# A change to a kernel

A Trainium2 kernel in Tile for eight cores. Each change is traced through the code before it is run; then its result is given, and at the end why.

## The inputs

From the reference program:

~~~python
D_MODEL = 2048
BATCH = 1
SEQ = 256
DEPTH = 1
HEAD_DIM = 128
A_Q_HEADS = 8
A_KV_HEADS = 2
A_GROUP = A_Q_HEADS // A_KV_HEADS
A_HALF_WINDOW = 128
A_BLOCK = 128
B_PATTERNS = ((128, 1), (512, 4), (2048, 16))
B_N_GROUPS = len(B_PATTERNS)
B_HEADS_PER_GROUP = 4
B_HEADS = B_N_GROUPS * B_HEADS_PER_GROUP
B_BLOCK = 64
N_BUCKETS = 32
MAX_DISTANCE = 1024
N_BIAS_HEADS = A_Q_HEADS + B_HEADS
A_Q_W = A_Q_HEADS * HEAD_DIM
A_KV_W = A_KV_HEADS * HEAD_DIM
B_W = B_HEADS * HEAD_DIM
B_OUT_W = B_HEADS_PER_GROUP * HEAD_DIM
IN_PROJ_W = A_Q_W + 2 * A_KV_W + 3 * B_W + 2 * D_MODEL
D_FF = 11 * D_MODEL // 4
CONV_WIDTH = 3
PLE_DIM = 256
RMS_EPS = 1e-6
NEG_INF = -1e30
kernel_name = "hybrid_gated_window_dilated_encoder"
_drawn_inputs = setup_float32
def setup_float32(seed: int = 0) -> dict:
    key = jax.random.key(0)
    ks = jax.random.split(key, 20)
    f32 = jnp.float32
    def nrm(k, shape, scale):
        return jax.random.normal(k, shape, f32) * scale
    def gain(k, shape):
        return 1.0 + 0.05 * jax.random.normal(k, shape, f32)
    return {
        "x": nrm(ks[0], (BATCH, SEQ, D_MODEL), 1.0),
        "p": nrm(ks[1], (DEPTH, BATCH, SEQ, PLE_DIM), 1.0),
        "rel_bias_table": nrm(ks[2], (N_BUCKETS, N_BIAS_HEADS), 0.5),
        "attn_norm": gain(ks[3], (DEPTH, D_MODEL)),
        "w_in": nrm(ks[4], (DEPTH, D_MODEL, IN_PROJ_W), D_MODEL ** -0.5),
        "sink_a": nrm(ks[5], (DEPTH, A_Q_HEADS), 0.5),
        "w_branch_a": nrm(ks[6], (DEPTH, A_Q_W, D_MODEL), A_Q_W ** -0.5),
        "w_branch_b": nrm(ks[7], (DEPTH, B_OUT_W, D_MODEL), B_OUT_W ** -0.5),
        "w_out": nrm(ks[8], (DEPTH, D_MODEL, D_MODEL), D_MODEL ** -0.5),
        "ffn_norm": gain(ks[9], (DEPTH, D_MODEL)),
        "w_ffn_gate": nrm(ks[10], (DEPTH, D_MODEL, D_FF), D_MODEL ** -0.5),
        "w_ffn_up": nrm(ks[11], (DEPTH, D_MODEL, D_FF), D_MODEL ** -0.5),
        "conv_w": nrm(ks[12], (DEPTH, CONV_WIDTH, D_FF), CONV_WIDTH ** -0.5),
        "conv_b": nrm(ks[13], (DEPTH, D_FF), 0.02),
        "w_ffn_down": nrm(ks[14], (DEPTH, D_FF, D_MODEL), D_FF ** -0.5),
        "ple_norm": gain(ks[15], (DEPTH, D_MODEL)),
        "w_ple_gate": nrm(ks[16], (DEPTH, D_MODEL, D_MODEL), D_MODEL ** -0.5),
        "w_ple_proj": nrm(ks[17], (DEPTH, PLE_DIM, D_MODEL), PLE_DIM ** -0.5),
        "final_norm": gain(ks[18], (D_MODEL,)),
    }
def setup_float32(seed=0):
    import zlib
    import numpy as np
    out = dict(_drawn_inputs(seed))
    spreads = {}
    factors = {'attn_norm': 6.223, 'sink_a': 8.0, 'conv_b': 25.226, 'ple_norm': 54.928, 'ffn_norm': 6.725}
    for name, (base, spread) in spreads.items():
        noise = np.random.default_rng([zlib.crc32(name.encode()), seed]).standard_normal(out[name].shape)
        drawn = base * np.exp(spread * noise) if base else spread * noise
        out[name] = __import__('jax').numpy.asarray(drawn.astype(out[name].dtype))
    for name, factor in factors.items():
        out[name] = (out[name] * factor).astype(out[name].dtype)
    return out
def setup_inputs():
    return {k: jnp.asarray(v).astype(jnp.bfloat16) for k, v in setup_float32(0).items()}
~~~

## The kernel

This version passes the check below. Parts that the changes do not touch are left out, as marked.

~~~python
import math
from contextlib import ExitStack
import ml_dtypes
import numpy as np
import concourse.bass as bass
from concourse import mybir
from concourse.kernels.custom_comms.operand import DstId, remote_transfer
from concourse.libnrt import (
    PhysicalAddress,
    get_dma_mask_from_physical,
    logical_to_physical_core_id,
)
from concourse.masks import make_identity
BF = mybir.dt.bfloat16
F16 = mybir.dt.float16
F32 = mybir.dt.float32
ACT = mybir.ActivationFunctionType
ALU = mybir.AluOpType
AX = mybir.AxisListType
ENG = mybir.EngineType
EPS = 1e-6
NEG = -1e30
QK = 128 ** -0.25
def input_shard_spec():
    c = ("core_a", "core_b", "hbm")
    col3 = (None, None, c)
    return {
        "w_branch_a": col3,
        "w_branch_b": col3,
# ... lines 30 to 41 left out
def _bucket(d):
    n = abs(d)
    side = 16 if d > 0 else 0
    if n < 8:
        return side + n
    nf = np.float32(n)
    large = 8 + int(
        np.float32(np.log(np.float32(nf / np.float32(8))))
        / np.float32(math.log(1024 / 8))
        * np.float32(8)
    )
    return side + min(large, 15)
def _bias_basis():
    oh = np.zeros((36, 516), np.float32)
    for i in range(511):
        d = i - 255
        oh[_bucket(d), i] = 1.0
        ok = (abs(d) <= 128, abs(d) <= 64, d % 4 == 0 and abs(d) <= 256, d % 16 == 0)
        for kind in range(4):
            oh[32 + kind, i] = 0.0 if ok[kind] else NEG
    oh[32:36, 512:516] = np.eye(4)
    return oh.astype(ml_dtypes.bfloat16)
def _chip_phys(arm):
    first = arm.logical - arm.logical % 8
    return [logical_to_physical_core_id(first + r, arm.node_id_4, trn_type="TRN2") for r in range(8)]
def _engines(ps, pd, taken, n):
    free = get_dma_mask_from_physical(ps, pd) & ~taken
    mine = [e for e in range(16) if free >> e & 1][:n]
    assert len(mine) == n
    return sum(1 << e for e in mine)
def kernel(tc, ins, outs):
    nc = tc.nc
    PE, VE, SE, GP, SP = nc.tensor, nc.vector, nc.scalar, nc.gpsimd, nc.sync
    G = [list(range(8))]
    pid = nc.partition_id()
    jh = nc.snap(pid // 2)
    hf = nc.snap(pid % 2)
    qd = nc.snap(pid // 4)
    mb = nc.snap(pid % 4)
# ... lines 81 to 89 left out
    ]
    basis_d = nc.inline_tensor(_bias_basis())
    brow_d = nc.dram_tensor("bias_rows", [4, 512], BF)
    with ExitStack() as es:
        cst = es.enter_context(tc.sbuf_pool(name="cst", bufs=1))
        wp = es.enter_context(tc.sbuf_pool(name="wp", bufs=1))
        rx = es.enter_context(tc.sbuf_pool(name="rx", bufs=1))
        wk = es.enter_context(tc.sbuf_pool(name="wk", bufs=1))
        ov_p = es.enter_context(tc.sbuf_pool(name="ovp", bufs=1))
        ph_p = es.enter_context(tc.sbuf_pool(name="php", bufs=1))
        KB = 1024
        cur = [0, 0]
        def early(shape, dt, name, late=0):
            n = int(np.prod(shape[1:])) * (2 if dt in (BF, F16) else 4)
            n = (n + 31) // 32 * 32
            t = ph_p.tile(shape, dt, name=name, offset=cur[late])
            cur[late] += n
            return t
        def lateT(shape, dt, name):
            return early(shape, dt, name, 1)
        ps = es.enter_context(tc.psum_pool(name="ps", bufs=1))
        def mmt(shape=(128, 256), dt=F32):
            return ps.tile(list(shape), dt, name="mm", tag="mm", bufs=6)
        def tpt(shape, dt):
            return ps.tile(list(shape), dt, name="tp", tag="tp", bufs=2)
        rkb = rx.tile([128, 3, 256], F16, name="rkb")
        rqb = rx.tile([128, 3, 128], F16, name="rqb")
        rvb = rx.tile([128, 3, 256], F16, name="rvb")
        rka = rx.tile([128, 256], F16, name="rka")
        rva = rx.tile([128, 256], F16, name="rva")
        rqa = rx.tile([128, 256], F16, name="rqa")
        e1b = rx.tile([128, 8, 128], F16, name="e1b")
        e1a = rx.tile([128, 8, 256], F16, name="e1a")
        e2 = [rx.tile([128, 8, 256], BF, name=f"e2_{i}") for i in range(2)]
        e3 = [rx.tile([128, 8, 256], BF, name=f"e3_{i}") for i in range(2)]
        e3s = rx.tile([128, 2, 8], F32, name="e3s")
        ea = [rx.tile([128, 8, 256], BF, name=f"ea_{i}") for i in range(5)]
        eah = rx.tile([64, 8, 256], BF, name="eah")
        e5 = e3
        e5s = rx.tile([128, 2, 8], F32, name="e5s")
        e6 = e2
        e6s = rx.tile([128, 24], F32, name="e6s")
        shared = [rkb, rqb, rvb, rka, rva, rqa, e1b, e1a, *e2, *e3, e3s, *ea, eah, e5s, e6s]
        es.enter_context(tc.manual_schedule(engines={ENG.PE, ENG.Activation, ENG.DVE, ENG.Pool, ENG.SP}))
        cc = es.enter_context(
            tc.collective(replica_groups=G, shared_outs=[t[:] for t in shared], sems=42)
        )
        free_sems = list(cc.sems)
        def bcast(dst, src):
            s = free_sems.pop(0)
            inc = cc.remote_dma_broadcast_einops(dst, src, remote_sem=s, repeat="R p f -> S p R f")
            cc.wait_inc(s, inc, acquire=[dst])
        def half(t):
            return slice(t * 128, (t + 1) * 128)
        stream = []
        depth = [3]
        def after(d, inst, why):
            tc.add_manual_dep(
                d.ins,
                inst.ins.name,
                mybir.DependencyInfo(mybir.DependencyClass.Sync, mybir.DependencyReason.DATA),
                reason=why,
            )
        def wload(dst, src, free=False, hold=None):
            d = SP.dma_start(out=dst, in_=src)
            if not free:
                after(d, stream[-depth[0]], "bounded weight stream")
            if hold is not None:
                after(d, hold, "behind an exchange")
            stream.append(d)
        x_in = ins["x"][0]
        xs = early([128, 2, 2048], BF, "xs")
        xv = x_in.rearrange("(t p) d -> p t d", p=128)
        warm = ph_p.tile([128, 512], F16, name="warm", offset=28 * KB)
        VE.memset(warm[:], 0.0)
        warm1 = cst.tile([128, 1], F32, name="warm1")
        VE.memset(warm1[:], 0.0)
        SE.activation(out=warm1[:], in_=warm1[:], func=ACT.Exp)
        for t in range(2):
            for h in range(2):
                SP.dma_start(out=xs[:, t, h * 1024:(h + 1) * 1024], in_=xv[:, t, h * 1024:(h + 1) * 1024])
        w_in = ins["w_in"][0].rearrange("(k p) n -> p k n", p=128)
        wu = [ov_p.tile([128, 16, 256], BF, name=f"wu{i}", offset=i * 8 * KB) for i in range(3)]
        def load_unit(i, n, h, free):
            k = slice(16 // n * h, 16 // n * (h + 1))
            wload(wu[i][:, k, :], w_in[:, k, bass.ds(offs[i], 256)], free)
        vec = cst.tile([16, 128], BF, name="vec")
        SP.dma_start(out=vec[0:16, :], in_=ins["attn_norm"][0].rearrange("(a b) -> a b", b=128))
        load_unit(0, 2, 0, True)
        load_unit(0, 2, 1, True)
        tbf = cst.tile([32, 20], BF, name="tbf")
        SP.dma_start(out=tbf[:], in_=ins["rel_bias_table"][:, :])
        basis = cst.tile([36, 516], BF, name="basis")
        SP.dma_start(out=basis[:], in_=basis_d[:])
        load_unit(1, 2, 0, True)
        load_unit(1, 2, 1, True)
        snk = cst.tile([128, 8], BF, name="snk")
        SP.dma_start(out=snk[:], in_=ins["sink_a"][0].partition_broadcast(128))
        ident = cst.tile([128, 128], BF, name="ident")
        make_identity(nc, ident[:])
        identh = cst.tile([128, 128], F16, name="identh")
        GP.tensor_copy(out=identh[:], in_=ident[:])
        mhalf = cst.tile([128, 2], F32, name="mhalf")
        GP.memset(mhalf[:], -0.5)
        cinv = cst.tile([128, 2, 16], F32, name="cinv")
        GP.memset(cinv[:, 0, :], 1.0 / 2048)
        GP.memset(cinv[:, 1, :], 4.0 / 2048)
        flip = cst.tile([128, 128], BF, name="flip")
        GP.memset(flip[:], 0.0)
        GP.affine_select(out=flip[:], in_=flip[:], compare_op=ALU.not_equal, fill=1.0, base=-127, pattern=[[1, 128]], channel_multiplier=1)
        identf = cst.tile([128, 128], F32, name="identf")
        make_identity(nc, identf[:])
        onesf = cst.tile([128, 128], F32, name="onesf")
        GP.memset(onesf[:], 1.0)
        ones1 = cst.tile([128, 1], BF, name="ones1")
        GP.memset(ones1[:], 1.0)
        wps = mmt([128, 512])
        for i in range(13):
            PE.matmul(wps[:], lhsT=warm[:, 0:128], rhs=warm[:], start=True, stop=True)
        def rstd_of(ms, name):
            r = wk.tile([128, ms.shape[1]], F32, name=name + "_r")
            GP.tensor_tensor(out=r[:], in0=ms, in1=mhalf[:, 0:ms.shape[1]], op=ALU.pow)
            return r
        def mean_sq(parts, name, four=0):
            n = parts.shape[1]
            ms = wk.tile([128, 1], F32, name=name + "_ms")
            pj = wk.tile([128, n], F32, name=name + "_pj")
            VE.tensor_tensor_reduce(out=pj[:], in0=parts, in1=cinv[:, four, 0:n], scale=1.0, scalar=EPS * (4 if four else 1), op0=ALU.mult, op1=ALU.add, accum_out=ms[:])
            return ms
        xT = early([128, 16, 256], F16, "xT")
        junk = [ph_p.tile([128, 1024], BF, name=f"junk{i}", offset=(24 + 2 * i) * KB) for i in range(2)]
        ssq0 = [wk.tile([128, 3], F32, name=f"ssq0{t}") for t in range(2)]
        def stat(t, c0, c1, col, eng):
            src = xs[:, t, c0:c1]
            if eng is SE:
                SE.activation(out=junk[0][:, 0:c1 - c0], in_=src, func=ACT.Square, accum_out=ssq0[t][:, col:col + 1])
            else:
                VE.tensor_tensor_reduce(out=junk[1][:, 0:c1 - c0], in0=src, in1=src, scale=1.0, scalar=0.0, op0=ALU.mult, op1=ALU.add, accum_out=ssq0[t][:, col:col + 1])
        stat(0, 0, 1024, 0, SE)
        stat(0, 1024, 1568, 1, VE)
        stat(0, 1568, 2048, 2, SE)
        r0 = [rstd_of(mean_sq(ssq0[0][:], "r00")[:], "r00")]
        stat(1, 0, 832, 0, VE)
        stat(1, 832, 1024, 1, SE)
        def scale_x(t, c, eng):
            cs = slice(c * 1024, (c + 1) * 1024)
            eng.tensor_scalar(out=xs[:, t, cs].bitcast(F16), in0=xs[:, t, cs], scalar1=r0[t][:], scalar2=None, op0=ALU.mult)
        stat(1, 1024, 2048, 2, SE)
        scale_x(0, 0, VE)
        scale_x(0, 1, VE)
        vps = tpt([128, 16], BF)
        gv = cst.tile([128, 16], F32, name="gv")
        PE.transpose(vps[:], vec[0:16, :], ident[0:16, 0:16])
        VE.tensor_copy(out=gv[:], in_=vps[:])
        r0.append(rstd_of(mean_sq(ssq0[1][:], "r01")[:], "r01"))
        def x_cols(t, k0, n, eng):
            tp = mmt([128, n, 128], F16)
            for k in range(k0, k0 + n):
                PE.transpose(tp[:, k - k0, :], xs[:, t, k * 128:(k + 1) * 128].bitcast(F16), identh[:])
            if eng is VE:
                VE.tensor_tensor(out=xT[:, k0:k0 + n, half(t)], in0=tp[:], in1=gv[:, k0:k0 + n].unsqueeze(2).to_broadcast([128, n, 128]), op=ALU.mult)
            else:
                for k in range(k0, k0 + n):
                    SE.activation(out=xT[:, k, half(t)], in_=tp[:, k - k0, :], func=ACT.Copy, scale=gv[:, k:k + 1])
        for k0, n, eng in ((0, 5, VE), (5, 3, SE), (8, 4, VE), (12, 4, SE)):
            x_cols(0, k0, n, eng)
        for c in range(2):
            scale_x(1, c, VE)
        tb = cst.tile([36, 4], BF, name="tb")
        GP.tensor_copy(out=tb[0:32, 0:1], in_=tbf[:, bass.ds(pid, 1)])
        for g in range(3):
            GP.tensor_copy(out=tb[0:32, 1 + g:2 + g], in_=tbf[:, bass.ds(jh + (8 + 4 * g), 1)])
        GP.tensor_copy(out=tb[32:36, :], in_=basis[32:36, 512:516])
        brow = cst.tile([4, 512], BF, name="brow")
        snkc = cst.tile([128, 1], F32, name="snkc")
        GP.tensor_copy(out=snkc[:], in_=snk[:, bass.ds(pid, 1)])
        def bias_rows():
            bps = mmt([4, 512])
            PE.matmul(bps[:], lhsT=tb[:], rhs=basis[0:36, 0:512], start=True, stop=True)
            SE.copy(out=brow[:], in_=bps[:])
            SE.dma_start(out=brow_d[:, :], in_=brow[:])
        def bc_rows(r):
            diag = wk.tile([128, 2, 128], F32, name="dg")
            for t in range(2):
                VE.tensor_scalar(out=diag[:, t, :], in0=identf[:], scalar1=r[:, t:t + 1], scalar2=None, op0=ALU.mult)
            bp = tpt([128, 256], F32)
            for t in range(2):
                PE.matmul(bp[:, t * 128:(t + 1) * 128], lhsT=onesf[:], rhs=diag[:, t, :], start=True, stop=True)
            return bp
        tu = [early([128, 2, 256], F16, f"tu{i}") for i in range(3)]
        ks, qs, vs, kas, vas, qas = [free_sems.pop(0) for _ in range(6)]
        def send(i):
            for arm in tc.SwitchCoreId([ENG.Pool]):
                phys = _chip_phys(arm)
                me = arm.logical % 8
                quad, m = me // 4, me % 4
                todo = []
                if m < 3:
                    for s in range(4):
                        if i == 0:
                            todo.append((4 * quad + s, 4, ks, tu[0][:, s // 2, :], rkb[:, m, :]))
                        elif i == 1:
                            o = 128 * (s % 2)
                            todo.append((4 * quad + s, 4, qs, tu[1][:, s // 2, o:o + 128], rqb[:, m, :]))
                        else:
                            todo.append((4 * quad + s, 4, vs, tu[2][:, s // 2, :], rvb[:, m, :]))
                elif i == 0:
                    for r in [r for r in range(8) if r // 4 != quad] + [r for r in range(8) if r // 4 == quad]:
                        todo.append((r, 2, vas if quad else kas, tu[0][:, r // 4, :], rva[:] if quad else rka[:]))
                else:
                    for s in range(2):
                        todo.append((4 * quad + 2 * (i - 1) + s, 8, qas, tu[i][:, s, :], rqa[:]))
                taken, transfers = 0, []
                for r, n, sem, src, dst in todo:
                    mask = _engines(arm.pa.phys % 8, phys[r] % 8, taken, n)
                    taken |= mask
                    pa = PhysicalAddress.from_phys(phys[r])
                    transfers.append(
                        remote_transfer(
                            dst_ids=[DstId(rid=pa.rid, pnc=pa.pnc)],
                            dma_engine_mask=mask,
                            remote_sem=sem.sem,
                            src=src,
                            dst=dst,
                        )
                    )
                cc.remote_dma_fused(transfers)
        def later_weights():
            wa = wp.tile([128, 8, 256], BF, name="wa")
            wb = wp.tile([128, 4, 256], BF, name="wb")
            wo = wp.tile([128, 8, 2, 256], BF, name="wo")
            xo = wk.tile([128, 2, 256], BF, name="xo")
            wload(wb[:], ins["w_branch_b"][0].rearrange("(k p) n -> p k n", p=128))
            wav = ins["w_branch_a"][0].rearrange("(k p) n -> p k n", p=128)
            for h in range(2):
                wload(wa[:, 4 * h:4 * h + 4], wav[:, 4 * h:4 * h + 4])
            wload(xo[:], xv[:, :, bass.ds(pid * 256, 256)])
            wov = ins["w_out"][0].rearrange("(r c p) n -> p r c n", p=128, c=2)
            for c in range(2):
                for h in range(2):
                    wload(wo[:, 4 * h:4 * h + 4, c], wov[:, 4 * h:4 * h + 4, c])
            cw = cst.tile([4, 704], BF, name="cw")
            SP.dma_start(out=cw[0:3, :], in_=ins["conv_w"][0])
            SP.dma_start(out=cw[3:4, :], in_=ins["conv_b"][:, :])
            pin = wk.tile([128, 2, 256], BF, name="pin")
            wpp = wp.tile([128, 2, 256], BF, name="wpp")
            ga = wp.tile([128, 16, 2, 256], BF, name="gua")
            fgb = cst.tile([128, 256], BF, name="fgb")
            gb = wp.tile([128, 16, 2, 448], BF, name="gub")
            return wa, wb, wo, xo, cw, ga, gb, pin, wpp, fgb
        def load_gua(h0, h1, hold=None):
            for h in range(h0, h1):
                for i, w in enumerate(("w_ffn_gate", "w_ffn_up")):
                    v = ins[w][0].rearrange("(k p) n -> p k n", p=128)
                    wload(gua[:, 4 * h:4 * h + 4, i, :], v[:, 4 * h:4 * h + 4, 0:256], hold=hold if i == 0 and h == h0 else None)
        def load_gub(h0, h1, hold):
            for h in range(h0, h1):
                for i, w in enumerate(("w_ffn_gate", "w_ffn_up")):
                    v = ins[w][0].rearrange("(k p) n -> p k n", p=128)
                    wload(gub[:, 2 * h:2 * h + 2, i, :], v[:, 2 * h:2 * h + 2, 256:704], hold=hold if i == 0 and h == h0 else None)
        def proj_part(p, w, ks, ts):
            for k in ks:
                for i in range(2):
                    PE.matmul(p[i][:, ts], lhsT=w[:, k, i * 128:(i + 1) * 128], rhs=xT[:, k, ts], start=(k == 0), stop=(k == 15))
        def proj2(w):
            p = [mmt(), mmt()]
            proj_part(p, w, range(16), slice(0, 256))
            return p
        def evac(i, p):
            VE.tensor_scalar(out=tu[i][:, 0, :], in0=p[0][:], scalar1=QK, scalar2=None, op0=ALU.mult)
            SE.mul(out=tu[i][:, 1, :], in_=p[1][:], mul=QK)
            send(i)
        bias = early([128, 5, 256], BF, "bias")
        def bias_windows():
            wb_row = brow_d[1, bass.ds(128 - hf * 128, 256)]
            SP.dma_start(out=bias[:, 2:5, :], in_=bass.AP(wb_row.tensor, wb_row.offset, [[1, 128], [512, 3], [1, 256]]))
            wa_row = brow_d[0, 0:256]
            SP.dma_start(out=bias[:, 0:2, :], in_=bass.AP(wa_row.tensor, wa_row.offset, [[1, 128], [128, 2], [1, 256]]))
        u0 = [mmt(), mmt()]
        proj_part(u0, wu[0], range(8), half(0))
        x_cols(1, 0, 5, VE)
# ... lines 371 to 376 left out
        for h in range(4):
            load_unit(2, 4, h, False)
        wg = [ov_p.tile([128, 16, 256], BF, name=f"wg{i}", offset=(24 + 8 * i) * KB) for i in range(2)]
        for i in (1, 0):
            if i == 0:
                bias_windows()
            for h in range(4):
                wload(wg[i][:, 4 * h:4 * h + 4, :], w_in[:, 4 * h:4 * h + 4, bass.ds(pid * 256 + (6144 + 2048 * i), 256)])
        vec2 = cst.tile([4, 128], BF, name="vec2")
        SP.dma_start(out=vec2[0:2, :], in_=ins["ffn_norm"][0].rearrange("(a b) -> a b", b=128))
        SP.dma_start(out=vec2[2:4, :], in_=ins["ple_norm"][0].rearrange("(a b) -> a b", b=128))
        wa, wb, wo, xo, cw, gua, gub, pin, wpp, fgb = later_weights()
        mx = wk.tile([128, 5], F32, name="mx")
        nm = wk.tile([128, 3], F32, name="nm")
        pe = early([128, 5, 256], F16, "pe")
        pn = early([128, 5, 256], F16, "pn")
        dn = wk.tile([128, 5], F32, name="dn")
        den = wk.tile([128, 3], F32, name="den")
        rc = wk.tile([128, 3], F32, name="rc")
        sk = wk.tile([128, 2], F32, name="sk")
        scp = {}
        def score(b):
            s = mmt()
            PE.matmul(s[:], lhsT=flip, rhs=bias[:, 1 - b if b < 2 else b, :], start=True, stop=False)
            if b < 2:
                PE.matmul(s[:], lhsT=rqa[:, b * 128:(b + 1) * 128], rhs=rka[:], start=False, stop=True)
            else:
                PE.matmul(s[:], lhsT=rqb[:, b - 2, :], rhs=rkb[:, b - 2, :], start=False, stop=True)
            VE.tensor_reduce(out=mx[:, b:b + 1], in_=s[:], axis=AX.X, op=ALU.max)
            scp[b] = s
        def expo(b, c):
            SE.activation(out=pe[:, b, :], in_=scp[b][:], func=ACT.Exp, bias=nm[:, c:c + 1], accum_out=dn[:, b:b + 1])
        def norm(b, c):
            VE.tensor_scalar(out=pn[:, b, :], in0=pe[:, b, :], scalar1=rc[:, c:c + 1], scalar2=0.5 / QK, op0=ALU.mult, op1=ALU.mult)
        tg = ph_p.tile([128, 2, 2, 256], F32, name="tg", offset=0)
        def gate_part(p, i, ct, ks):
            for k in ks:
                PE.matmul(p[:], lhsT=wg[i][:, k, ct * 128:(ct + 1) * 128], rhs=xT[:, k, :], start=(k == 0), stop=(k == 15))
            if ks.stop == 16:
                SE.activation(out=tg[:, i, ct, :], in_=p[:], func=ACT.Tanh, scale=0.5)
        def gate(i, ct):
            gate_part(mmt(), i, ct, range(16))
        def scores_b():
            for b in (2, 3, 4):
                score(b)
            VE.tensor_reduce(out=nm[:, 2:3], in_=mx[:, 2:5], axis=AX.X, op=ALU.max, negate=True)
            for b in (2, 3, 4):
                expo(b, 2)
        def soft_b():
            VE.tensor_reduce(out=den[:, 2:3], in_=dn[:, 2:5], axis=AX.X, op=ALU.add)
            VE.reciprocal(out=rc[:, 2:3], in_=den[:, 2:3])
            for b in (2, 3, 4):
                norm(b, 2)
        evac(0, u0)
        cc.wait_inc(ks, 12, acquire=[rkb[:]])
        cc.wait_inc(kas, 2, acquire=[rka[:]])
        cc.wait_inc(vas, 2, acquire=[rva[:]])
        evac(1, proj2(wu[1]))
        cc.wait_inc(qs, 12, acquire=[rqb[:]])
        evac(2, proj2(wu[2]))
        scores_b()
        soft_b()
        cc.wait_inc(vs, 12, acquire=[rvb[:]])
        cc.wait_inc(qas, 8, acquire=[rqa[:]])
        gate(1, 0)
        vb = early([128, 2, 3, 128], F16, "vb")
        va = early([128, 2, 128], F16, "va")
        tp = tpt([128, 2, 4, 128], F16)
        for kt in range(2):
            for g in range(3):
                PE.transpose(tp[:, kt, g, :], rvb[:, g, kt * 128:(kt + 1) * 128], identh[:])
            PE.transpose(tp[:, kt, 3, :], rva[:, kt * 128:(kt + 1) * 128], identh[:])
        SE.copy(out=vb[:], in_=tp[:, :, 0:3, :])
        SE.copy(out=va[:], in_=tp[:, :, 3, :])
        for b in (0, 1):
            score(b)
            VE.tensor_scalar(out=nm[:, b:b + 1], in0=mx[:, b:b + 1], scalar1=snkc[:], scalar2=-1.0, op0=ALU.max, op1=ALU.mult)
            expo(b, b)
            SE.activation(out=sk[:, b:b + 1], in_=nm[:, b:b + 1], func=ACT.Exp, bias=snkc[:])
        pbT = early([128, 2, 3, 128], F16, "pbT")
        tp = tpt([128, 2, 3, 128], F16)
# ... lines 458 to 460 left out
        VE.tensor_copy(out=pbT[:], in_=tp[:])
        for b in (0, 1):
            VE.tensor_tensor(out=den[:, b:b + 1], in0=dn[:, b:b + 1], in1=sk[:, b:b + 1], op=ALU.add)
            VE.reciprocal(out=rc[:, b:b + 1], in_=den[:, b:b + 1])
            norm(b, b)
        gate(0, 0)
        y = wk.tile([128, 384], F16, name="y")
        yb = mmt([128, 128])
        for g in range(3):
            for kt in range(2):
                PE.matmul(yb[:], lhsT=vb[:, kt, g, :], rhs=pbT[:, kt, g, :], start=(g == 0 and kt == 0), stop=(g == 2 and kt == 1))
        SE.copy(out=y[:, 256:384], in_=yb[:])
        bcast(e1b[:], y[:, 256:384])
        paT = early([128, 2, 256], F16, "paT")
        g11 = mmt()
        gate_part(g11, 1, 1, range(4))
        for t in range(2):
            tp = tpt([128, 2, 128], F16)
            for kt in range(2):
                PE.transpose(tp[:, kt, :], pn[:, t, kt * 128:(kt + 1) * 128], identh[:])
            VE.tensor_copy(out=paT[:, :, half(t)], in_=tp[:])
        gate_part(g11, 1, 1, range(4, 10))
        ya = mmt()
        for t in range(2):
            for kt in range(2):
                PE.matmul(ya[:, half(t)], lhsT=va[:, kt, :], rhs=paT[:, kt, half(t)], start=(kt == 0), stop=(kt == 1))
        y_done = VE.tensor_copy(out=y[:, 0:256], in_=ya[:])
        bcast(e1a[:], y[:, 0:256])
        gate_part(g11, 1, 1, range(10, 16))
        load_gua(0, 1, y_done)
        wload(pin[:], ins["p"][0, 0].rearrange("(t p) n -> p t n", p=128))
        wload(wpp[:], ins["w_ple_proj"][0].rearrange("(k p) n -> p k n", p=128))
        gv2 = cst.tile([128, 4], F32, name="gv2")
        tp = tpt([128, 4], BF)
        PE.transpose(tp[:], vec2[:], ident[0:4, 0:4])
        VE.tensor_copy(out=gv2[:], in_=tp[:])
        xoT = wk.tile([128, 2, 256], BF, name="xoT")
        xoTg = wk.tile([128, 2, 256], F32, name="xoTg")
        tp = tpt([128, 2, 256], BF)
        for ct in range(2):
            for t in range(2):
                PE.transpose(tp[:, ct, t * 128:(t + 1) * 128], xo[:, t, ct * 128:(ct + 1) * 128], ident[:])
        VE.tensor_copy(out=xoT[:], in_=tp[:])
        for ct in range(2):
            SE.activation(out=xoTg[:, ct, :], in_=tp[:, ct, :], func=ACT.Copy, scale=gv2[:, ct:ct + 1])
        def ple_inputs():
            for t in range(2):
                p = mmt()
                for k in range(2):
                    PE.matmul(p[:], lhsT=pT[:, k, half(t)], rhs=wpp[:, k, :], start=(k == 0), stop=(k == 1))
                SE.mul(out=pph[:, t, :], in_=p[:], mul=0.5)
        mg = wk.tile([128, 2, 256], BF, name="mg")
        tB = wk.tile([128, 2, 256], F32, name="tB")
        def branch_b(ct):
            pB = mmt()
            for j in range(4):
                PE.matmul(pB[:], lhsT=wb[:, j, half(ct)], rhs=e1b[:, 2 * j:2 * j + 2, :], start=(j == 0), stop=(j == 3))
            VE.scalar_tensor_tensor(out=tB[:, ct, :], in0=tg[:, 1, ct, :], scalar=1.0, in1=pB[:], op0=ALU.add, op1=ALU.mult)
        def branch_a(ct, ts):
            n = ts.stop - ts.start
            pA = mmt([128, n])
            for r in range(8):
                PE.matmul(pA[:], lhsT=wa[:, r, half(ct)], rhs=e1a[:, r, ts], start=(r == 0), stop=(r == 7))
            tA = wk.tile([128, 256], F32, name="tA", tag="tA", bufs=1)[:, 0:n]
            VE.scalar_tensor_tensor(out=tA, in0=tg[:, 0, ct, ts], scalar=1.0, in1=pA[:], op0=ALU.add, op1=ALU.mult)
            d = VE.tensor_tensor(out=mg[:, ct, ts], in0=tA, in1=tB[:, ct, ts], op=ALU.add)
            bcast(e2[ct][:, :, ts], mg[:, ct, ts])
            return d
# ... lines 529 to 539 left out
        SE.activation(out=warm1[:], in_=warm1[:], func=ACT.Gelu_apprx_tanh)
        def send_stats(sqt, dst, t, name):
            st = tpt([128, 1], F32)
            for ct in range(2):
                PE.matmul(st[:], lhsT=sqt[:, ct, half(t)], rhs=ones1[:], start=(ct == 0), stop=(ct == 1))
            sts = wk.tile([128, 1], F32, name=f"{name}_st{t}")
            VE.tensor_copy(out=sts[:], in_=st[:])
            bcast(dst[:, t, :].unsqueeze(2), sts[:])
        x1 = wk.tile([128, 2, 256], F32, name="x1")
        x1g = wk.tile([128, 2, 256], F32, name="x1g")
        xg = wk.tile([128, 2, 256], BF, name="xg")
        sq = wk.tile([128, 2, 256], BF, name="sq")
# ... lines 552 to 556 left out
        cwT = cst.tile([128, 6, 4], F32, name="cwT")
# ... lines 558 to 561 left out
        VE.tensor_copy(out=cwT[:, 0:5, :], in_=tp[:, 0:5, :])
        VE.tensor_copy(out=cwT[0:64, 5, :], in_=tp[0:64, 5, :])
        pT = ph_p.tile([128, 2, 256], BF, name="pT", offset=28 * KB)
        pph = ph_p.tile([128, 2, 256], F32, name="pph", offset=26 * KB)
        tp = tpt([128, 2, 256], BF)
        for ct in range(2):
            for t in range(2):
                PE.transpose(tp[:, ct, half(t)], pin[:, t, half(ct)], ident[:])
        SE.copy(out=pT[:], in_=tp[:])
# ... lines 571 to 584 left out
        SP.dma_start(out=fgb[:], in_=ins["final_norm"][:].partition_broadcast(128))
        wdv = ins["w_ffn_down"][0].rearrange("(r q) n -> q r n", r=8)
        wd = []
        for i in range(5):
            t = ov_p.tile([128, 8, 256], BF, name=f"wd{i}", offset=4 * i * KB)
# ... lines 590 to 592 left out
        wdh = ov_p.tile([64, 8, 256], BF, name="wdh", offset=20 * KB)
        wload(wdh[:], wdv[640:704])
        wpl = ov_p.tile([128, 8, 2, 256], BF, name="wpl", offset=24 * KB)
# ... lines 596 to 615 left out
        def gu(k, h, i):
            if i < 2:
                return gua[:, k, h, i * 128:(i + 1) * 128]
            return gub[:, k, h, (i - 2) * 128:(i - 1) * 128]
        head = [(mmt(), 0, 0), (mmt(), 1, 0), (mmt(), 0, 1), (mmt(), 1, 1)]
        for rs in (range(6), range(6, 8)):
# ... lines 622 to 628 left out
            if rs.start == 0:
                r1 = wk.tile([128, 2], F32, name="r1")
# ... lines 631 to 633 left out
        for n_, (p, h, i) in enumerate(head):
            for k in range(16):
                PE.matmul(p[:, 128:256], lhsT=gu(k, h, i), rhs=e3[k % 2][:, k // 2, 128:256], start=(k == 0), stop=(k == 15))
                if n_ == 2 and k == 5:
                    bp = bc_rows(r1)
                    r1b = wk.tile([128, 256], F32, name="r1b")
# ... lines 640 to 643 left out
        for ct in range(2):
            SE.activation(out=x1g[:, ct, :], in_=x1[:, ct, :], func=ACT.Copy, scale=gv2[:, 2 + ct:3 + ct])
        def part(i, p, ks):
            for h in range(2):
                for k in ks:
                    PE.matmul(p[h][:], lhsT=gu(k, h, i), rhs=e3[k % 2][:, k // 2, :], start=(k == 0), stop=(k == 15))
# ... lines 650 to 680 left out
        def down(t, ct, i0, i1, p):
            for i in range(i0, i1):
                w, a = (wd[i], ea[i]) if i < 5 else (wdh, eah)
                for r in range(8):
                    PE.matmul(p[:], lhsT=w[:, r, half(ct)], rhs=a[:, r, half(t)], start=(i == 0 and r == 0), stop=(i == 5 and r == 7))
        def down_post(t, ct, p):
            VE.scalar_tensor_tensor(out=xg2[:, ct, half(t)], in0=p[:], scalar=gv2[:, 2 + ct:3 + ct], in1=x1g[:, ct, half(t)], op0=ALU.mult, op1=ALU.add)
            bcast(e5[ct][:, :, half(t)], xg2[:, ct, half(t)])
            VE.tensor_tensor(out=x2[:, ct, half(t)], in0=p[:], in1=x1[:, ct, half(t)], op=ALU.add)
            SE.activation(out=sq2[:, ct, half(t)], in_=x2[:, ct, half(t)], func=ACT.Square)
        def ple_mm(t, ct, pp, cs=slice(0, 256), rs=range(8)):
            for r in rs:
                PE.matmul(pp[:], lhsT=e5[ct][:, r, half(t)], rhs=wpl[:, r, ct, cs], start=(ct == 0 and r == 0), stop=(ct == 1 and r == 7))
        def x2_rows(t):
            tpx = tpt([128, 256], F32)
            for ct in range(2):
                PE.transpose(tpx[:, half(ct)], x2[:, ct, half(t)], identf[:])
            VE.tensor_tensor(out=x2t[:, t, :], in0=tpx[:], in1=pph[:, t, :], op=ALU.add)
        def half_rstd(t):
            return rstd_of(mean_sq(e5s[:, t, :], f"r2{t}", 1)[:], f"r2{t}")
        def ple_tanh(t, pp, r2h, cs):
            SE.activation(out=ths[t][:, cs], in_=pp[:], func=ACT.Tanh, scale=r2h[:])
        def ple_x3(t, cs):
            VE.tensor_tensor(out=thm[t][:, cs], in0=ths[t][:, cs], in1=pph[:, t, cs], op=ALU.mult)
            VE.tensor_tensor(out=x3[:, t, cs], in0=thm[t][:, cs], in1=x2t[:, t, cs], op=ALU.add)
            VE.tensor_tensor(out=x3f[:, t, cs], in0=x3[:, t, cs], in1=fgb[:, cs], op=ALU.mult)
        def ple_sq(t, cs, i):
            SE.activation(out=junk2[:, cs], in_=x3[:, t, cs], func=ACT.Square, accum_out=ssq3[:, i:i + 1])
        def send_x3(t, cs):
            bcast(e6[t][:, :, cs], x3f[:, t, cs])
        def send_ssq3(t):
            bcast(e6s[:, 8 * t:8 * t + 8 * (t + 1)].rearrange("p (r c) -> p r c", r=8), ssq3[:, t:2 * t + 1])
        ssq3 = wk.tile([128, 3], F32, name="ssq3")
        p0 = [mmt([128, 128]), mmt([128, 128])]
        p1 = [mmt([128, 128]), mmt([128, 128])]
        for p, t in ((p0, 0), (p1, 1)):
            for ct in range(2):
                down(t, ct, 0, 3, p[ct])
        for p, t in ((p0, 0), (p1, 1)):
            for ct in range(2):
                down(t, ct, 3, 4, p[ct])
        for ct in range(2):
            down(0, ct, 4, 6, p0[ct])
            down_post(0, ct, p0[ct])
        down(1, 0, 4, 6, p1[0])
        down_post(1, 0, p1[0])
        send_stats(sq2, e5s, 0, "s2")
        down(1, 1, 4, 6, p1[1])
        down_post(1, 1, p1[1])
        pp = [mmt(), mmt([128, 128]), mmt([128, 128])]
        r20 = half_rstd(0)
        x2_rows(0)
        ple_mm(0, 0, pp[0], rs=range(6))
        send_stats(sq2, e5s, 1, "s2")
        ple_mm(0, 0, pp[0], rs=range(6, 8))
        ple_mm(0, 1, pp[0])
        r21 = half_rstd(1)
        x2_rows(1)
        def last_rstd(t):
            return rstd_of(mean_sq(e6s[:, 8 * t:8 * t + 8 * (t + 1)], f"r3{t}")[:], f"r3{t}")
        full = slice(0, 256)
        for c in range(2):
            for ct in range(2):
                ple_mm(1, ct, pp[1 + c], half(c))
        ple_tanh(0, pp[0], r20, full)
        ple_x3(0, full)
        ple_tanh(1, pp[1], r21, half(0))
        ple_sq(0, full, 0)
        send_ssq3(0)
        send_x3(0, full)
        ple_x3(1, half(0))
        ple_tanh(1, pp[2], r21, half(1))
        ple_sq(1, half(0), 1)
        send_x3(1, half(0))
        r30 = last_rstd(0)
        ple_x3(1, half(1))
        ple_sq(1, half(1), 2)
        send_ssq3(1)
        send_x3(1, half(1))
        ov = outs[0][0].rearrange("(t p) d -> p t d", p=128)
        o = [ph_p.tile([128, 2048], BF, name=f"o{t}", offset=t * 4 * KB) for t in range(2)]
        def store(t, r3, c0, c1, eng):
            ef = e6[t][:].rearrange("p r f -> p (r f)")
            if eng is VE:
                VE.tensor_scalar(out=o[t][:, c0:c1], in0=ef[:, c0:c1], scalar1=r3[:], scalar2=None, op0=ALU.mult)
            else:
                SE.activation(out=o[t][:, c0:c1], in_=ef[:, c0:c1], func=ACT.Copy, scale=r3[:])
        store(0, r30, 0, 1024, VE)
        store(0, r30, 1024, 2048, SE)
# ... lines 770 to 773 left out
        for t, c0, c1 in ((0, 0, 1024), (0, 1024, 2048), (1, 0, 512), (1, 512, 1280), (1, 1280, 2048)):
            SP.dma_start(out=ov[:, t, c0:c1], in_=o[t][:, c0:c1])
~~~

## The check

Each version is built for the chip and then run in the instruction-level simulator with its race detector on. The run must end, and the outputs must be finite and agree with the reference within bounds. A version can fail by a data race, a semaphore race, a deadlock, NaN or inf, wrong values, a read of memory that it has not written, or a refusal by the build. The simulator fills memory that was never written with NaN and refuses most reads of bytes that still belong to an earlier tile. Tile gives a tile its slot at its first write; tiles of one tag take their slots in the order in which the code first writes them, while other ready work may be reordered; a deadlock over slots is found when the kernel is built. The race detector takes semaphore waits and drains, with what follows from them, as order. Queue order serves between TensorE's matmuls and transposes, except in the row-tile case below; on another engine it does not order a compute instruction's write after an earlier compute instruction's read, whatever the distance. It also counts as data races, when nothing orders them, two engines on one PSUM bank and 32-partition quadrant, reads included; two matmuls from different row tiles of one tiling mode into one bank and quadrant; and two Pool instructions in which different Q7 cores both read or both write the same 16 partitions, the cores being counted from each operand's start partition. A wait on an engine's compute instruction covers its earlier compute instructions. Most reads of SBUF or PSUM bytes last written under another tensor's name are refused, padding included.

## Change 1, to the kernel above

~~~diff
--- before.py
+++ after.py
@@ -128,7 +128,7 @@
         e5 = e3
         e5s = rx.tile([128, 2, 8], F32, name="e5s")
         e6 = e2
-        e6s = rx.tile([128, 24], F32, name="e6s")
+        e6s = rx.tile([128, 32], F32, name="e6s")
         shared = [rkb, rqb, rvb, rka, rva, rqa, e1b, e1a, *e2, *e3, e3s, *ea, eah, e5s, e6s]
         es.enter_context(tc.manual_schedule(engines={ENG.PE, ENG.Activation, ENG.DVE, ENG.Pool, ENG.SP}))
         cc = es.enter_context(
@@ -165,22 +165,27 @@
         warm1 = cst.tile([128, 1], F32, name="warm1")
         VE.memset(warm1[:], 0.0)
         SE.activation(out=warm1[:], in_=warm1[:], func=ACT.Exp)
+        vec = cst.tile([16, 128], BF, name="vec")
+        tbf = cst.tile([32, 20], BF, name="tbf")
+        basis = cst.tile([36, 516], BF, name="basis")
+        small = [
+            (vec[0:16, :], ins["attn_norm"][0].rearrange("(a b) -> a b", b=128)),
+            (tbf[:], ins["rel_bias_table"][:, :]),
+            (basis[:], basis_d[:]),
+        ]
         for t in range(2):
             for h in range(2):
                 SP.dma_start(out=xs[:, t, h * 1024:(h + 1) * 1024], in_=xv[:, t, h * 1024:(h + 1) * 1024])
+                if small:
+                    dst, src = small.pop(0)
+                    SP.dma_start(out=dst, in_=src)
         w_in = ins["w_in"][0].rearrange("(k p) n -> p k n", p=128)
         wu = [ov_p.tile([128, 16, 256], BF, name=f"wu{i}", offset=i * 8 * KB) for i in range(3)]
         def load_unit(i, n, h, free):
             k = slice(16 // n * h, 16 // n * (h + 1))
             wload(wu[i][:, k, :], w_in[:, k, bass.ds(offs[i], 256)], free)
-        vec = cst.tile([16, 128], BF, name="vec")
-        SP.dma_start(out=vec[0:16, :], in_=ins["attn_norm"][0].rearrange("(a b) -> a b", b=128))
         load_unit(0, 2, 0, True)
         load_unit(0, 2, 1, True)
-        tbf = cst.tile([32, 20], BF, name="tbf")
-        SP.dma_start(out=tbf[:], in_=ins["rel_bias_table"][:, :])
-        basis = cst.tile([36, 516], BF, name="basis")
-        SP.dma_start(out=basis[:], in_=basis_d[:])
         load_unit(1, 2, 0, True)
         load_unit(1, 2, 1, True)
         snk = cst.tile([128, 8], BF, name="snk")
@@ -194,9 +199,6 @@
         cinv = cst.tile([128, 2, 16], F32, name="cinv")
         GP.memset(cinv[:, 0, :], 1.0 / 2048)
         GP.memset(cinv[:, 1, :], 4.0 / 2048)
-        flip = cst.tile([128, 128], BF, name="flip")
-        GP.memset(flip[:], 0.0)
-        GP.affine_select(out=flip[:], in_=flip[:], compare_op=ALU.not_equal, fill=1.0, base=-127, pattern=[[1, 128]], channel_multiplier=1)
         identf = cst.tile([128, 128], F32, name="identf")
         make_identity(nc, identf[:])
         onesf = cst.tile([128, 128], F32, name="onesf")
@@ -204,7 +206,7 @@
         ones1 = cst.tile([128, 1], BF, name="ones1")
         GP.memset(ones1[:], 1.0)
         wps = mmt([128, 512])
-        for i in range(13):
+        for i in range(12):
             PE.matmul(wps[:], lhsT=warm[:, 0:128], rhs=warm[:], start=True, stop=True)
         def rstd_of(ms, name):
             r = wk.tile([128, ms.shape[1]], F32, name=name + "_r")
@@ -218,7 +220,7 @@
             return ms
         xT = early([128, 16, 256], F16, "xT")
         junk = [ph_p.tile([128, 1024], BF, name=f"junk{i}", offset=(24 + 2 * i) * KB) for i in range(2)]
-        ssq0 = [wk.tile([128, 3], F32, name=f"ssq0{t}") for t in range(2)]
+        ssq0 = [wk.tile([128, 3 - t], F32, name=f"ssq0{t}") for t in range(2)]
         def stat(t, c0, c1, col, eng):
             src = xs[:, t, c0:c1]
             if eng is SE:
@@ -229,19 +231,17 @@
         stat(0, 1024, 1568, 1, VE)
         stat(0, 1568, 2048, 2, SE)
         r0 = [rstd_of(mean_sq(ssq0[0][:], "r00")[:], "r00")]
-        stat(1, 0, 832, 0, VE)
-        stat(1, 832, 1024, 1, SE)
+        stat(1, 0, 1024, 0, SE)
         def scale_x(t, c, eng):
             cs = slice(c * 1024, (c + 1) * 1024)
             eng.tensor_scalar(out=xs[:, t, cs].bitcast(F16), in0=xs[:, t, cs], scalar1=r0[t][:], scalar2=None, op0=ALU.mult)
-        stat(1, 1024, 2048, 2, SE)
-        scale_x(0, 0, VE)
-        scale_x(0, 1, VE)
+        stat(1, 1024, 2048, 1, SE)
         vps = tpt([128, 16], BF)
         gv = cst.tile([128, 16], F32, name="gv")
         PE.transpose(vps[:], vec[0:16, :], ident[0:16, 0:16])
         VE.tensor_copy(out=gv[:], in_=vps[:])
-        r0.append(rstd_of(mean_sq(ssq0[1][:], "r01")[:], "r01"))
+        scale_x(0, 0, VE)
+        scale_x(0, 1, VE)
         def x_cols(t, k0, n, eng):
             tp = mmt([128, n, 128], F16)
             for k in range(k0, k0 + n):
@@ -253,6 +253,8 @@
                     SE.activation(out=xT[:, k, half(t)], in_=tp[:, k - k0, :], func=ACT.Copy, scale=gv[:, k:k + 1])
         for k0, n, eng in ((0, 5, VE), (5, 3, SE), (8, 4, VE), (12, 4, SE)):
             x_cols(0, k0, n, eng)
+            if k0 == 0:
+                r0.append(rstd_of(mean_sq(ssq0[1][:], "r01")[:], "r01"))
         for c in range(2):
             scale_x(1, c, VE)
         tb = cst.tile([36, 4], BF, name="tb")
@@ -394,18 +396,20 @@
         den = wk.tile([128, 3], F32, name="den")
         rc = wk.tile([128, 3], F32, name="rc")
         sk = wk.tile([128, 2], F32, name="sk")
-        scp = {}
+        sc = ph_p.tile([128, 4, 256], F32, name="sc", offset=4 * KB)
+        slot = {2: 0, 3: 1, 4: 2, 0: 3, 1: 0}
+        def rev(ap):
+            n = ap.shape[-1]
+            return bass.AP(ap.tensor, ap.offset + n - 1, [list(d) for d in ap.ap[:-1]] + [[-1, n]])
         def score(b):
             s = mmt()
-            PE.matmul(s[:], lhsT=flip, rhs=bias[:, 1 - b if b < 2 else b, :], start=True, stop=False)
             if b < 2:
-                PE.matmul(s[:], lhsT=rqa[:, b * 128:(b + 1) * 128], rhs=rka[:], start=False, stop=True)
+                PE.matmul(s[:], lhsT=rev(rqa[:, b * 128:(b + 1) * 128]), rhs=rka[:], start=True, stop=True)
             else:
-                PE.matmul(s[:], lhsT=rqb[:, b - 2, :], rhs=rkb[:, b - 2, :], start=False, stop=True)
-            VE.tensor_reduce(out=mx[:, b:b + 1], in_=s[:], axis=AX.X, op=ALU.max)
-            scp[b] = s
+                PE.matmul(s[:], lhsT=rev(rqb[:, b - 2, :]), rhs=rkb[:, b - 2, :], start=True, stop=True)
+            VE.tensor_tensor_reduce(out=sc[:, slot[b], :], in0=s[:], in1=bias[:, 1 - b if b < 2 else b, :], scale=1.0, scalar=-3e38, op0=ALU.add, op1=ALU.max, accum_out=mx[:, b:b + 1])
         def expo(b, c):
-            SE.activation(out=pe[:, b, :], in_=scp[b][:], func=ACT.Exp, bias=nm[:, c:c + 1], accum_out=dn[:, b:b + 1])
+            SE.activation(out=pe[:, b, :], in_=sc[:, slot[b], :], func=ACT.Exp, bias=nm[:, c:c + 1], accum_out=dn[:, b:b + 1])
         def norm(b, c):
             VE.tensor_scalar(out=pn[:, b, :], in0=pe[:, b, :], scalar1=rc[:, c:c + 1], scalar2=0.5 / QK, op0=ALU.mult, op1=ALU.mult)
         tg = ph_p.tile([128, 2, 2, 256], F32, name="tg", offset=0)
@@ -469,7 +473,7 @@
         for g in range(3):
             for kt in range(2):
                 PE.matmul(yb[:], lhsT=vb[:, kt, g, :], rhs=pbT[:, kt, g, :], start=(g == 0 and kt == 0), stop=(g == 2 and kt == 1))
-        SE.copy(out=y[:, 256:384], in_=yb[:])
+        SE.copy(out=y[:, 256:384], in_=rev(yb[:]))
         bcast(e1b[:], y[:, 256:384])
         paT = early([128, 2, 256], F16, "paT")
         g11 = mmt()
@@ -484,7 +488,8 @@
         for t in range(2):
             for kt in range(2):
                 PE.matmul(ya[:, half(t)], lhsT=va[:, kt, :], rhs=paT[:, kt, half(t)], start=(kt == 0), stop=(kt == 1))
-        y_done = VE.tensor_copy(out=y[:, 0:256], in_=ya[:])
+        for t in range(2):
+            y_done = VE.tensor_copy(out=y[:, half(t)], in_=rev(ya[:, half(t)]))
         bcast(e1a[:], y[:, 0:256])
         gate_part(g11, 1, 1, range(10, 16))
         load_gua(0, 1, y_done)
@@ -709,8 +714,8 @@
         def send_x3(t, cs):
             bcast(e6[t][:, :, cs], x3f[:, t, cs])
         def send_ssq3(t):
-            bcast(e6s[:, 8 * t:8 * t + 8 * (t + 1)].rearrange("p (r c) -> p r c", r=8), ssq3[:, t:2 * t + 1])
-        ssq3 = wk.tile([128, 3], F32, name="ssq3")
+            bcast(e6s[:, 16 * t:16 * t + 16].rearrange("p (r c) -> p r c", r=8), ssq3[:, 2 * t:2 * t + 2])
+        ssq3 = wk.tile([128, 4], F32, name="ssq3")
         p0 = [mmt([128, 128]), mmt([128, 128])]
         p1 = [mmt([128, 128]), mmt([128, 128])]
         for p, t in ((p0, 0), (p1, 1)):
@@ -727,36 +732,38 @@
         send_stats(sq2, e5s, 0, "s2")
         down(1, 1, 4, 6, p1[1])
         down_post(1, 1, p1[1])
-        pp = [mmt(), mmt([128, 128]), mmt([128, 128])]
+        pp = [[mmt([128, 128]) for c in range(2)] for t in range(2)]
         r20 = half_rstd(0)
         x2_rows(0)
-        ple_mm(0, 0, pp[0], rs=range(6))
+        ple_mm(0, 0, pp[0][0], half(0))
         send_stats(sq2, e5s, 1, "s2")
-        ple_mm(0, 0, pp[0], rs=range(6, 8))
-        ple_mm(0, 1, pp[0])
-        r21 = half_rstd(1)
+        ple_mm(0, 1, pp[0][0], half(0))
+        for ct in range(2):
+            ple_mm(0, ct, pp[0][1], half(1))
         x2_rows(1)
         def last_rstd(t):
-            return rstd_of(mean_sq(e6s[:, 8 * t:8 * t + 8 * (t + 1)], f"r3{t}")[:], f"r3{t}")
-        full = slice(0, 256)
+            return rstd_of(mean_sq(e6s[:, 16 * t:16 * t + 16], f"r3{t}")[:], f"r3{t}")
         for c in range(2):
             for ct in range(2):
-                ple_mm(1, ct, pp[1 + c], half(c))
-        ple_tanh(0, pp[0], r20, full)
-        ple_x3(0, full)
-        ple_tanh(1, pp[1], r21, half(0))
-        ple_sq(0, full, 0)
-        send_ssq3(0)
-        send_x3(0, full)
-        ple_x3(1, half(0))
-        ple_tanh(1, pp[2], r21, half(1))
-        ple_sq(1, half(0), 1)
-        send_x3(1, half(0))
+                ple_mm(1, ct, pp[1][c], half(c))
+        def step(t, c):
+            ple_x3(t, half(c))
+            ple_sq(t, half(c), 2 * t + c)
+            if c == 1:
+                send_ssq3(t)
+            send_x3(t, half(c))
+        ple_tanh(0, pp[0][0], r20, half(0))
+        ple_x3(0, half(0))
+        ple_sq(0, half(0), 0)
+        send_x3(0, half(0))
+        r21 = half_rstd(1)
+        ple_tanh(0, pp[0][1], r20, half(1))
+        step(0, 1)
+        ple_tanh(1, pp[1][0], r21, half(0))
+        step(1, 0)
         r30 = last_rstd(0)
-        ple_x3(1, half(1))
-        ple_sq(1, half(1), 2)
-        send_ssq3(1)
-        send_x3(1, half(1))
+        ple_tanh(1, pp[1][1], r21, half(1))
+        step(1, 1)
         ov = outs[0][0].rearrange("(t p) d -> p t d", p=128)
         o = [ph_p.tile([128, 2048], BF, name=f"o{t}", offset=t * 4 * KB) for t in range(2)]
         def store(t, r3, c0, c1, eng):
~~~

### Trace

1. Hunks, in order.
   - `e6s` goes from 24 to 32 fp32 columns in pool `rx`.
   - The DMAs of `vec`, `tbf` and `basis` move in between the four `xs` loads, through a list `small`.
   - `flip` is removed, and the warm-up matmuls go from 13 to 12.
   - `ssq0[1]` shrinks to 2 columns. Both of its sums of squares go to ScalarE, the `gv` copy moves ahead of `scale_x(0, ...)`, and `r0.append` moves into the `x_cols(0, ...)` loop.
   - `scp` is replaced by `sc` in `ph_p` at 4 KB with `slot`. `rev` is new. `score` becomes one matmul plus `tensor_tensor_reduce`, and `expo` reads `sc`.
   - `y` is evacuated through `rev`: once for `yb`, twice for `ya`.
   - `ssq3` gets 4 columns and `send_ssq3` sends 2 per half.
   - `pp` becomes four [128,128] tiles of tag `mm`; the tail runs in four steps, with one more `send_x3`.

2. Early loads. The trips of `(t, h)` are (0,0), (0,1), (1,0), (1,1); the list has 3 entries, so the last trip finds it empty and `if small:` skips. The small loads were never appended to `stream`, and the `load_unit` calls that append keep their order, so `stream[-depth[0]]` names the same loads. `vec` is written whole before `PE.transpose(vps[:], vec[0:16, :], ...)`; `tbf` and `basis` are read later still. Closed by those writes standing earlier under the same names.

3. Statistics. `ssq0[t]` has `3 - t` columns: 3, then 2. For t=1 the writes are `stat(1, 0, 1024, 0, SE)` and `stat(1, 1024, 2048, 1, SE)`, so columns 0 and 1 are both written and cover 2048 elements. The output `junk[0][:, 0:1024]` fits exactly. `mean_sq` takes n = 2 and reads `cinv[:, 0, 0:2]`, which GpSimd has set. Is `r0[1]` present when used? It is appended after the first `x_cols(0, 0, 5, VE)`, and `scale_x(1, c, VE)` comes after the loop. Could `scale_x(0, ...)` overwrite `xs` ahead of its statistic? Its scalar `r0[0]` depends on all three columns of `ssq0[0]`. Closed.

4. Does removing `flip` keep the mathematics? `flip` had 1 where p + m = 127, so the old product gave score row q the row `bias[127 - q]`. The new stationary operand is reversed: row m holds query 127 - m, and `in1=bias[...]` adds `bias[m]` to it. With m = 0 that is query 127 with bias row 0; the old pairing was q = 127 with bias row 0. With m = 64 it is query 63 with bias row 64, as before. Row maximum, exponent and reciprocal act per partition, and `snkc` comes from a `partition_broadcast`, so the row order does not touch it. The transposed probabilities have reversed query columns, hence `yb` and each `half(t)` of `ya` do too. `rev(yb[:])` and `rev(ya[:, half(t)])` undo it, one block of 128 at a time, matching the blocks of `rqa[:, b * 128:(b + 1) * 128]`. The keys are not reversed. The values agree.

5. Is `rev` well formed? For `rqa[:, 128:256]`, n = 128, the offset becomes 128 + 127 = 255 and the last dimension is `[-1, 128]`, covering 255 down to 128, inside the row. For `rqb[:, 2, :]` it is 256 + 127 = 383, inside 384. Dim 0 still steps one row, which is what the Trainium skill (SBUF page) asks. For the stationary operand, the TensorE page gives a column step range of -1,023 to 1,024 for fast weight load, so -1 is inside. The PSUM reads are fp32, start at aligned addresses, and stay in one bank; `y` is written forward. The tensor handle is kept, so the name is that of the acquired tile. How the builder's overlap tracker handles a negative step is not printed; that is a residual uncertainty and not a finding.

6. Is the fused reduction legal and right? `in0` is PSUM, `in1` is SBUF bf16: one PSUM tensor input. `out` is fp32 in SBUF. In `mean_sq`, `scalar=EPS` enters as the seed of the sum, so -3e38 is the seed of the maximum; it is finite in fp32 and below the mask value of -1e30. Each query has distance 0 among its keys in the window, so the maximum is a real score. `expo` then reads the biased value and subtracts the joint maximum of blocks 2 to 4, or for blocks 0 and 1 the larger of the block's maximum and `snkc`. No NaN follows.

7. Whose bytes does `sc` take? 4 x 256 x 4 = 4096 bytes at 4 KB, so 4 to 8 KB. `xs` is 2 x 2048 x 2 = 8 KB from 0; `xT` starts at 8 KB; `tg` is 4 KB from 0 and does not meet `sc`. Is `xs` finished with? Its transposes feed `xT`, and `evac(0, u0)` needs the completed projection; `score(2)` follows in `scores_b`. Lines 371 to 376 are left out; they sit before that point. The tile release gives the order to the first VectorE write. `o[1]` at 4 KB comes at the end, long after `expo(1, 1)`.

8. Slots of `sc`: 2, 3, 4 take 0, 1, 2; `score(0)` takes 3; `score(1)` takes 0 again. ScalarE's `expo(2, 2)` read slot 0 earlier, and it is the same tile, so the write after read is a tracked cross-engine dependency. A read of slot 0 by `expo(1, 1)` follows its own write. The `s` bank is now freed by the VectorE instruction, earlier than before. ScalarE no longer touches that bank.

9. Tail PSUM. Tag `mm` has 6 slots; `p0` and `p1` hold 4. First writes are pp[0][0], pp[0][1], pp[1][0], pp[1][1], the order of creation. By then every `down_post` has been issued, and these free the old four without needing any `pp`. Does the accumulation group of pp[0][0] survive the `send_stats` between its two parts? `st` is of tag `tp`, another bank. Each pp tile starts at `ct == 0 and r == 0` and ends at `ct == 1 and r == 7`. Closed.

10. Sums of squares. `step(0, 1)` writes column 1, after `ple_sq(0, half(0), 0)`; `step(1, 0)` writes 2 and `step(1, 1)` writes 3. `send_ssq3(0)` reads 0:2 after both; `send_ssq3(1)` reads 2:4 after both. Receivers get 8 x 2 = 16 columns at 0:16 and 16:32, filling `e6s`; `mean_sq` takes n = 16, equal to the last dimension of `cinv`. The columns that each `last_rstd` reads are written before it.

11. Can the tail hang across cores? `half_rstd(1)` waits for statistics that each core sends before its first tail step. `last_rstd(0)` waits for `send_ssq3(0)`, which each core issues in `step(0, 1)`, earlier. No core's needed send stands behind its own wait. `e6` reuses `e2`: the first half-send depends on `e5` and `e5s` from all cores, which follow every core's use of `e2`, as before.

12. Semaphores: each `bcast` pops one of 42. The tail's `send_x3` count rises from 3 to 4. The total cannot be formed because `ffn_post` and others are left out. An empty list would stop the build; the printed lines do not show that.

13. No printed line yields a fault. The riskiest new access is `sc` over the second half of `xs`, closed by the projection and tile release ahead of `score(2)`. What remains is the unseen semaphore total and the tracking of the negative step. The forecast is a pass.

Verdict before the run: it passes the check (chance of passing: 73 in 100).

### Result

The version was refused by the build.

~~~text
AssertionError: matmul: the stationary operand (lhsT) lowers to [[384, 128], [-1, 128]], whose free dimension has a negative step; the compiler back end reads the stationary operand back to front, so lhsT cannot be reversed (the compiler back end: "RHS AP cannot have negative stride")
~~~

## Trying a fix

The message refuses a matmul whose `lhsT` has free dimension `[-1, 128]`. The row length 384 in `[384, 128]` is 3 x 128, the row of `rqb`, so `lhsT=rev(rqb[:, b - 2, :])` is meant; `rev(rqa[...])` makes the same slip. Change 1 set it off by moving the row reversal of `flip` into the stationary operand.

A repair must supply query row q with bias for d = j - q; this one does so without `flip`. If table column i holds d = 255 - i, window row q, column 255 - j holds that value: (q + 255 - j) gives d = j - q, and 128 more shifts the queries by 128. VectorE can then read the window backwards. No query is reversed, so `yb` and `ya` must be copied forward.

~~~diff
--- before.py
+++ after.py
@@ -55,5 +55,5 @@
     oh = np.zeros((36, 516), np.float32)
     for i in range(511):
-        d = i - 255
+        d = 255 - i
         oh[_bucket(d), i] = 1.0
         ok = (abs(d) <= 128, abs(d) <= 64, d % 4 == 0 and abs(d) <= 256, d % 16 == 0)
@@ -364,5 +364,5 @@
         bias = early([128, 5, 256], BF, "bias")
         def bias_windows():
-            wb_row = brow_d[1, bass.ds(128 - hf * 128, 256)]
+            wb_row = brow_d[1, bass.ds(hf * 128, 256)]
             SP.dma_start(out=bias[:, 2:5, :], in_=bass.AP(wb_row.tensor, wb_row.offset, [[1, 128], [512, 3], [1, 256]]))
             wa_row = brow_d[0, 0:256]
@@ -405,8 +405,8 @@
             s = mmt()
             if b < 2:
-                PE.matmul(s[:], lhsT=rev(rqa[:, b * 128:(b + 1) * 128]), rhs=rka[:], start=True, stop=True)
+                PE.matmul(s[:], lhsT=rqa[:, b * 128:(b + 1) * 128], rhs=rka[:], start=True, stop=True)
             else:
-                PE.matmul(s[:], lhsT=rev(rqb[:, b - 2, :]), rhs=rkb[:, b - 2, :], start=True, stop=True)
-            VE.tensor_tensor_reduce(out=sc[:, slot[b], :], in0=s[:], in1=bias[:, 1 - b if b < 2 else b, :], scale=1.0, scalar=-3e38, op0=ALU.add, op1=ALU.max, accum_out=mx[:, b:b + 1])
+                PE.matmul(s[:], lhsT=rqb[:, b - 2, :], rhs=rkb[:, b - 2, :], start=True, stop=True)
+            VE.tensor_tensor_reduce(out=sc[:, slot[b], :], in0=s[:], in1=rev(bias[:, b, :]), scale=1.0, scalar=-3e38, op0=ALU.add, op1=ALU.max, accum_out=mx[:, b:b + 1])
         def expo(b, c):
             SE.activation(out=pe[:, b, :], in_=sc[:, slot[b], :], func=ACT.Exp, bias=nm[:, c:c + 1], accum_out=dn[:, b:b + 1])
@@ -474,5 +474,5 @@
             for kt in range(2):
                 PE.matmul(yb[:], lhsT=vb[:, kt, g, :], rhs=pbT[:, kt, g, :], start=(g == 0 and kt == 0), stop=(g == 2 and kt == 1))
-        SE.copy(out=y[:, 256:384], in_=rev(yb[:]))
+        SE.copy(out=y[:, 256:384], in_=yb[:])
         bcast(e1b[:], y[:, 256:384])
         paT = early([128, 2, 256], F16, "paT")
@@ -489,6 +489,5 @@
             for kt in range(2):
                 PE.matmul(ya[:, half(t)], lhsT=va[:, kt, :], rhs=paT[:, kt, half(t)], start=(kt == 0), stop=(kt == 1))
-        for t in range(2):
-            y_done = VE.tensor_copy(out=y[:, half(t)], in_=rev(ya[:, half(t)]))
+        y_done = VE.tensor_copy(out=y[:, 0:256], in_=ya[:])
         bcast(e1a[:], y[:, 0:256])
         gate_part(g11, 1, 1, range(10, 16))
~~~

Every `lhsT` in `score` now runs forward. The windows end at column 128 + 127 + 255 = 510, inside 512, and blocks 0 and 1 take windows 0 and 1, so the bias matches the queries. The new risk is a step of -1 in a bf16 VectorE input, and whether the builder tracks it. The first fault may also hide another: the semaphore total with one more `send_x3`, or `sc` over the bytes of `xs`. A pass is likelier than not. Chance of passing: 76 in 100.

The patched version passed the check.

The run confirms that the build takes forward `lhsT` operands and that the mirrored table with `in1=rev(bias[:, b, :])` gives values within bounds; the patched version was not run on a chip. The patch cures the fault and adds no ordering. It gives up the reversed queries and the reversed copies into `y` of change 1, and keeps `flip` out. No hunk was tested alone. No other printed `lhsT` is reversed.

## Why change 1 failed

The deciding rule is in the message: the compiler back end refuses a negative free step on the stationary operand. Before the change every printed `lhsT` ran forward, and `flip` reversed the bias rows by a product, with no negative step in any operand. Reversing the bias where VectorE reads it keeps that step away from `lhsT`, and no check is silenced.

On a chip. The build refuses this version, so no program exists and nothing reaches a chip.

The trace in hindsight. Step 5 went wrong. It accepted the reversed operands because the Trainium skill (TensorE page) gives a fast-weight-load column step from -1,023 to 1,024 elements. That is a condition for that load mode, and the message disagrees with the page if the range is read as a permission for `lhsT`. The step did take the stationary operand on its own, but it closed it by that range alone and left only overlap tracking as doubt. No printed line of the kernel reversed a matmul operand before this change, so nothing in the code supported a reversed `lhsT`, and its acceptance by the build should have stayed open. Step 13 then falsely found no fault in any printed line and named `sc` the riskiest access instead.

Step 4's finding on values concerns a program that was never built, so no run tested it. On reversal, the patched version shows only that a backward read of `bias` by VectorE builds and passes.

To carry over. When a change reverses a matmul operand, settle the stationary operand on its own: the build refuses a negative free step on `lhsT`, while the patched version reverses a VectorE input instead and passes.
